# A change to a kernel

A Trainium2 kernel in raw Bass. Each change is traced through the code before it is run; then its result is given, and at the end why.

## The inputs

From the reference program:

~~~python
D_MODEL = 1024
BATCH = 1
SEQ = 2048
DEPTH = 1
DEC_BATCH = 1
DEC_SEQ = 32
PAST_LEN = 1024
CHUNK = 64
MIX_WIDTH = D_MODEL
SB_WIDTH = MIX_WIDTH // 2
SB_HEAD_DIM = 64
SB_HEADS = SB_WIDTH // SB_HEAD_DIM
POOL_WIDTH = MIX_WIDTH - SB_WIDTH
POOL_WINDOWS = (2, 4, 8, 16)
POOL_GROUPS = len(POOL_WINDOWS)
POOL_GC = POOL_WIDTH // POOL_GROUPS
POOL_HIST = max(POOL_WINDOWS) - 1
IN_WIDTH = 3 * SB_WIDTH + POOL_WIDTH
D_FF = -(-8 * D_MODEL // (3 * 256)) * 256
Q_BLOCK = 128
ALPHA = (2 * DEPTH) ** 0.25
BETA = (8 * DEPTH) ** -0.25
LN_EPS = 1e-5
kernel_name = "stickbreak_pool_hybrid_stream_step"
_drawn_inputs = setup_inputs
def setup_inputs(seed: int = 0) -> dict:
    key = jax.random.key(seed)
    ks = jax.random.split(key, 16)
    f32 = jnp.float32
    nrm = lambda k_, s: jax.random.normal(k_, s, f32)
    col_scale = jnp.concatenate([jnp.ones((2 * SB_WIDTH,), f32), jnp.full((SB_WIDTH,), BETA, f32),
                                 jnp.ones((POOL_WIDTH,), f32)])
    return {
        "x_prompt": nrm(ks[0], (BATCH, SEQ, D_MODEL)),
        "x_sample": nrm(ks[1], (DEC_BATCH, DEC_SEQ, D_MODEL)),
        "cache_k": nrm(ks[2], (DEC_BATCH, PAST_LEN, SB_HEADS, SB_HEAD_DIM)),
        "cache_v": nrm(ks[3], (DEC_BATCH, PAST_LEN, SB_HEADS, SB_HEAD_DIM)) * BETA,
        "state_pool": nrm(ks[4], (DEC_BATCH, POOL_HIST, POOL_WIDTH)),
        "w_in": nrm(ks[5], (D_MODEL, IN_WIDTH)) * (D_MODEL ** -0.5) * col_scale[None, :],
        "pool_w": nrm(ks[6], (POOL_GROUPS, POOL_GC, POOL_GC)) * (POOL_GC ** -0.5),
        "pool_scale": 1.0 + 0.02 * nrm(ks[7], (POOL_WIDTH,)),
        "w_out": nrm(ks[8], (MIX_WIDTH, D_MODEL)) * (MIX_WIDTH ** -0.5) * BETA,
        "ln1_g": 1.0 + 0.02 * nrm(ks[9], (D_MODEL,)),
        "ln1_b": 0.02 * nrm(ks[10], (D_MODEL,)),
        "w_gate": nrm(ks[11], (D_MODEL, D_FF)) * (D_MODEL ** -0.5),
        "w_up": nrm(ks[12], (D_MODEL, D_FF)) * (D_MODEL ** -0.5) * BETA,
        "w_down": nrm(ks[13], (D_FF, D_MODEL)) * (D_FF ** -0.5) * BETA,
        "ln2_g": 1.0 + 0.02 * nrm(ks[14], (D_MODEL,)),
        "ln2_b": 0.02 * nrm(ks[15], (D_MODEL,)),
    }
def setup_inputs(seed=0):
    import zlib
    import numpy as np
    out = dict(_drawn_inputs(seed))
    spreads = {}
    factors = {'cache_k': 20.968,
     'pool_scale': 22.05,
     'ln1_g': 2.813,
     'ln1_b': 2.873,
     'ln2_g': 8.238,
     'ln2_b': 8.231,
     'cache_v': 4.312}
    for name, (base, spread) in spreads.items():
        noise = np.random.default_rng([zlib.crc32(name.encode()), seed]).standard_normal(out[name].shape)
        drawn = base * np.exp(spread * noise) if base else spread * noise
        out[name] = __import__('jax').numpy.asarray(drawn.astype(out[name].dtype))
    for name, factor in factors.items():
        out[name] = (out[name] * factor).astype(out[name].dtype)
    return out
~~~

## The kernel

This version passes the check below. Parts that the changes do not touch are left out, as marked.

~~~python
import itertools
from collections import namedtuple
from contextlib import ExitStack, contextmanager
import concourse.bass as bass
from concourse import mybir
F32 = mybir.dt.float32
F32R = mybir.dt.float32r
ALU = mybir.AluOpType
ACT = mybir.ActivationFunctionType
P = 128
D = 1024
KD = D // P
SEQ = 2048
DEC = 32
# ... lines 15 to 29 left out
BLOCKS = 4
BT = 4
BW = BT * P
# ... lines 33 to 49 left out
ITEMS = list_items()
N = len(ITEMS)
BASE = [next(n for n in range(N) if ITEMS[n].block == b) for b in range(BLOCKS)] + [N]
def r32(ap):
    return ap.bitcast(F32)
def build(nc, x_prompt, x_sample, xT_prompt, xT_sample, cache_kT, cache_v, state_poolT, w_in, pool_w, pool_scaleT,
# ... lines 56 to 71 left out
    def sem(n):
        used.append(nc.alloc_semaphore(name=n))
        return used[-1]
    @contextmanager
    def phase():
        with ExitStack() as ctx:
# ... lines 78 to 81 left out
            with nc.Block() as block:
                @block.sync
                def _(sp):
# ... lines 85 to 89 left out
    def sb(ctx, n, shape, dt=F32):
        return ctx.enter_context(nc.sbuf_tensor(n, shape, dt))
    with top:
        passed = nc.alloc_semaphore(name="passed")
        bank = [top.enter_context(nc.psum_tensor(f"bank{i}", [P, 512], F32)) for i in range(8)]
# ... lines 95 to 100 left out
        with phase() as ctx:
            stream(nc, ctx, sem, sb, passed, bank, ident, ident_r, mask, mask_r, maskd_r, eps_t, qT_d, kT_d, kcT_d,
                   vp_d, vs_d, vc_d, mixT_d, xp, xs, xT_prompt, xT_sample, cache_kT, cv, state_poolT, w_in, pool_w,
                   pool_scaleT, w_out, ln1_g, ln1_b, w_gate, w_up, w_down, ln2_g, ln2_b, yp, ys, kp_out, vp_out, ks_out, vs_out, pp_out, ps_out)
def stream(nc, ctx, sem, sb, passed, bank, ident, ident_r, mask, mask_r, maskd_r, eps_t, qT_d, kT_d, kcT_d, vp_d, vs_d, vc_d,
           mixT_d, xp, xs, xT, xT_s, ckT, cv, state, w_in, pool_w, pool_scale, w_out, ln1_g, ln1_b, w_gate, w_up, w_down,
           ln2_g, ln2_b, yp, ys, kp_out, vp_out, ks_out, vs_out, pp_out, ps_out):
    XW = BW + DEC
    SAMPLE_ROWS, SAMPLE_COLS = slice(P - 2 * DEC, P - DEC), slice(XW + DEC - P, XW + DEC)
    LOW_ROWS, LOW_COLS = slice(P - DEC, P), slice(XW, XW + DEC)
# ... lines 111 to 114 left out
    PAIRS = FC // 2
# ... lines 116 to 121 left out
    stats, mv = sb(ctx, "stats", [P, BT + 1, 2, 6]), sb(ctx, "mv", [P, BT + 1, 2])
# ... lines 123 to 125 left out
        lo = sb(ctx, n, [P, *dims], F32R)
# ... lines 127 to 134 left out
    dw = [[sb(ctx, f"dw_hi{u}", [P, D], F32R), *twice(f"dw_lo{u}", (D,))] for u in range(2)]
    hT = [[sb(ctx, f"hT_hi{u}", [P, XW + DEC], F32R), *twice(f"hT_lo{u}", (XW,))] for u in range(2)]
    sb(ctx, "room", [P, ROOM // 4])
    room_end = nc.sbuf_base
    at = [0]
    def piece(n, dims, dt=F32R, rows=P):
        size = 4
        for x in dims:
            size *= x
        size = -(-size // 32) * 32
        at[0] += size
        assert at[0] <= ROOM
        return nc.alloc_sbuf_tensor_at(n, [rows, *dims], dt, offset=room_end - ROOM + at[0] - size)
    def again(n, dims, dt, rows=P):
        size = 4
        for d in dims:
            size *= d
        return nc.alloc_sbuf_tensor_at(n, [rows, *dims], dt, offset=room_end - ROOM + at[0] - size)
    k_st = [piece(f"k_st{u}", (BW,)) for u in range(RK)]
    v_st = [piece(f"v_st{u}", (BT, P)) for u in range(RV)]
    q_st = [piece(f"q_st{u}", (2, BW)) for u in range(2)]
    beta = [piece(f"beta{u}", (BW,), F32) for u in range(RB)]
    left = [piece(f"left{u}", (BW + 8,), F32) for u in range(RL)]
    aT = [[piece(f"aT{u}{j}", (BW,)) for j in range(2)] for u in range(2)]
    o_hi, o_lo = piece("o_hi", (BW,)), piece("o_lo", (BW,))
    o_t = again("o_t", (BW,), F32)
    o_top = nc.alloc_sbuf_tensor_at("o_top", [P, BW], F32, offset=room_end - ROOM + at[0] - 8 * BW)
    def rows_for(g):
        return slice(0, HD) if g % 2 == 0 else slice(HD, P)
    at[0] = 0
    mixT = [piece(f"mixT{j}", (KD, w)) for j, w in enumerate((XW + DEC, BW))]
    wo = []
    for u in range(2):
# ... lines 168 to 173 stand in the diff
        def tile(self, n, dims, dt=F32R, rows=P):
            size = 4
            for x in dims:
                size *= x
            t = nc.alloc_sbuf_tensor_at(n, [rows, *dims], dt, offset=self.at)
            self.at += -(-size // 32) * 32
            assert self.at <= self.end, n
            return t
# ... lines 182 to 186 left out
    slot3_room, acc_s_room = Places(gw3_from, 8 * KD * P), Places(acc_s_from, 4 * D)
    def staging(b, main, d_room, col_room):
        w, wide = (XW, S0 + DEC) if b == 0 else (BW, SEEN + BW)
        n = "first" if b == 0 else "later"
# ... lines 191 to 287 left out
    u_link, d_made, d_hi_done, d_lo_done = (sem(f"u_{n}") for n in ("link", "d", "d_hi", "d_lo"))
# ... lines 289 to 305 left out
    wo_hi, wo_lo, m_sums, m_added = (sem(n) for n in ("wo_hi", "wo_lo", "m_sums", "m_added"))
    bn, var, lnd, rs, centred, normed, shifted = (
        sem(f"n_{n}") for n in ("bn", "var", "ln", "rs", "centred", "normed", "shifted"))
    x_turned, x_hi, x_lo = (sem(f"x_{n}") for n in ("turned", "hi", "lo"))
    g_loaded = [sem(f"g_loaded{u}") for u in range(4)]
    d_loaded = [sem(f"d_loaded{u}") for u in range(2)]
    g_hi, g_lo, u_lo, d_hi, d_lo = (sem(n) for n in ("g_hi", "g_lo", "u_lo", "d_hi", "d_lo"))
    gate_up, sig, silu, prod, h_hi, h_lo, down, summed = (
        sem(f"f_{n}") for n in ("gate_up", "sig", "silu", "prod", "h_hi", "h_lo", "down", "sum"))
    y_stored, filled = sem("y_stored"), sem("filled")
    last_up, last_prod, last_hi, last_lo = (sem(f"last_{n}") for n in ("up", "prod", "hi", "lo"))
    folded = sem("folded")
    blank, made, cast = sem("c_blank"), sem("c_made"), sem("c_cast")
    gain_moved, end_normed, end_shifted = sem("end_gain"), sem("end_normed"), sem("end_shifted")
    GU_BANK, D_BANK, Z_BANK, T_BANK, O_BANK = 0, 2, 4, 6, 7
# ... lines 321 to 324 left out
    for n, it in enumerate(ITEMS):
# ... lines 326 to 343 left out
    for n, it in enumerate(ITEMS):
        if n == it.macro:
# ... lines 346 to 348 left out
            if it.first:
                last = max(m for m in range(N) if ITEMS[m].group == it.group)
# ... lines 351 to 356 left out
        it = ITEMS[u]
# ... lines 358 to 363 left out
        it = ITEMS[u]
# ... lines 365 to 372 left out
        return next(g for g, (lo, hi) in enumerate(SEGMENTS) if lo <= n < hi)
    def tiles_of(b):
        return BT + (b == BLOCKS - 1)
    def tile(b, t):
        return acc_s[:, :] if t == BT else acc[b % 2][:, t, :]
    def rows_of(t):
        return SAMPLE_ROWS if t == BT else slice(0, P)
    def cols_of(t):
        return SAMPLE_COLS if t == BT else slice(t * P, t * P + P)
    LEAD, PIECES = 13, 10
    MIX_SUM, MIX_ADD = LEAD + 3, LEAD + 4
    def mix_count(b):
        return 4 * sum(tiles_of(a) for a in range(b))
# ... lines 386 to 390 left out
    LN = [(1, 0), (1, 1), (2, 0), (1, 2), (2, 1), (1, 3), (2, 2), (2, 3)]
    ln_tiles = [sum(tiles_of(b) for _, b in LN[:i]) for i in range(len(LN) + 1)]
# ... lines 393 to 403 left out
        total, before = sum(weights), 0
# ... lines 405 to 418 left out
    def gu_bank(g, n):
        return bank[(GU_BANK if n == 0 else Z_BANK) + g]
    d_before = [2 * PAIRS * sum(tiles_of(a) for a in range(b)) for b in range(BLOCKS + 1)]
    def downs_done(b, p):
        return d_before[b] + 2 * tiles_of(b) * (p + 1)
# ... lines 424 to 428 left out
    with nc.Block() as block:
        @block.sync
        def _(sp):
# ... lines 432 to 451 left out
            def load_v(j):
# ... lines 453 to 460 left out
                if it.sample and it.first:
                    sp.dma_start(r32(slot[0:DEC, 0, :]), r32(vs_d[ld.head])).then_inc(v_loaded[ld.slot], 16)
# ... lines 463 to 529 left out
            def load_parameters(which, b):
                i = ln_index(which, b)
                if i:
                    sp.wait_ge(shifted, ln_tiles[i])
                for dst, src in zip((gain, bias), (ln1_g, ln1_b) if which == 1 else (ln2_g, ln2_b)):
                    sp.dma_start(dst[:], src.rearrange("(a n) -> a n", a=1).broadcast_to([P, D])).then_inc(par_loaded, 16)
# ... lines 536 to 555 left out
            def load_wo(b, c):
                if c >= 2:
                    sp.wait_ge(m_sums, mix_count(b) + (c - 1) * tiles_of(b))
                sp.dma_start(wo[c % 2][2][:], w_out[c])\
                  .then_inc(wo_loaded[c % 2], 16)
            def mixing(b, m):
# ... lines 562 to 579 left out
                if m == MIX_SUM + 4 * nt and b < BLOCKS - 1:
                    sp.wait_ge(m_sums, mix_count(b + 1))
                    begin_segment(b + 1)
            def background(slot):
                for kind, b, s in due.get(slot, ()):
                    (attention, mixing)[kind](b, s)
            def load_gate(L):
# ... lines 587 to 589 left out
                    sp.wait_ge(gate_up, L - 3)
                elif L < 3:
                    sp.wait_ge(p_done, NP - 2 + L)
                else:
                    for kind in (KEY, VALUE):
                        sp.wait_ge(col_stored[kind], col_stored_before(4 * BLOCKS))
# ... lines 596 to 602 stand in the diff
                else:
# ... lines 604 to 610 stand in the diff
                sp.dma_start(dst, tile(b, t)[rows_of(t), :]).then_inc(y_stored, 16)
            def load_w(n):
                kind, c = place(n)[1:]
                if n >= 3:
                    sp.wait_ge(p_done, n - 2)
                sp.dma_start(gw[(n + 2) % 3][2][:], w_in[W_COLUMN[kind] + c])\
# ... lines 617 to 626 left out
            def store_pair(n, dst, row):
                b, u = n // 16, pair_of(n)
                for j in range(2):
                    sp.dma_start(r32(dst[j, row:row + P, b * BW:(b + 1) * BW]), r32(qk[b][u][j][:, 0:BW]))\
                      .then_inc(parts_stored[u], 16)
                    if b == 0:
                        sp.dma_start(r32(dst[j, row:row + P, SEQ:TOK]), r32(qk[b][u][j][:, BW:XW]))\
# ... lines 634 to 641 left out
            def store_columns(n):
# ... lines 643 to 646 left out
                if b == 0:
                    sp.dma_start(dst_s[c * P:(c + 1) * P, :], col[b][kind][:, BW:XW]).then_inc(col_stored[kind], 16)
# ... lines 649 to 663 left out
            def load_cached_keys(t):
                if t:
                    sp.wait_ge(vc_lo, t)
                c, half = divmod(t, 2)
                sp.dma_start(kin[:], ckT[c * P:(c + 1) * P, half * SBW:(half + 1) * SBW]).then_inc(kc_loaded, 16)
            def store_cached_keys(t):
                sp.wait_ge(kc_lo, t + 1)
                c, half = divmod(t, 2)
# ... lines 672 to 764 left out
            for half in range(2):
                cols = slice(half * 512, half * 512 + 512)
                sp.wait_ge(end_shifted, half + 1)
# ... lines 768 to 772 left out
        def _(pe):
            def scores(n, heads):
# ... lines 775 to 778 left out
                if 0 in heads:
# ... lines 780 to 783 left out
                    if it.block >= 1 and n - BASE[it.block] < 4:
                        pe.wait_ge(m_added, mix_count(it.block))
                for h in heads:
# ... lines 787 to 790 left out
                    for j in range(2):
                        last = h == len(keys) - 1 and j == 1
# ... lines 793 to 865 left out
            def mixing(b, m):
# ... lines 867 to 875 left out
                if mix_count(b) + j >= 2:
                    pe.wait_ge(m_added, mix_count(b) + j - 1)
                products = ((0, 0), (0, 1), (1, 0))[0:2 if t == BT else 3]
# ... lines 879 to 882 left out
                x.then_inc(m_sums, 1)
            def background(slot):
                for kind, g, s in due.get(slot - FIRST_HEADS, ()):
                    if kind == ATTENTION:
                        first_heads(g, s)
                for kind, g, s in due.get(slot - 1, ()):
                    if kind == ATTENTION:
                        turning(g, s)
                for kind, b, s in due.get(slot, ()):
                    (attention, mixing)[kind](b, s)
            def turn_x(b, t):
                pe.wait_ge(shifted, ln_tiles[ln_index(1, b)] + t + 1)
                if b:
                    pe.wait_ge(prod, 2 * PAIRS * b)
                else:
                    pe.wait_ge(p_vlo, 4 * BLOCKS)
                    pe.wait_ge(pooled_lo, 4 * BLOCKS)
                pe.wait_ge(x_lo, XP + BT * b + t)
                for k in range(KD):
                    m = pe.transpose(bank[(GU_BANK if b else D_BANK) + k // 4][:, (k % 4) * P:(k % 4 + 1) * P],
                                     tile(b, t)[:, k * P:(k + 1) * P], ident[:, :])
                m.then_inc(x_turned, 1)
            def product(b, s):
# ... lines 906 to 908 left out
                first, w = parts[part]
# ... lines 910 to 915 left out
                hi, lo, _ = gw[(n + 2) % 3]
# ... lines 917 to 948 left out
            def gate(b, p, e, g, i):
                pair = PAIRS * b + p
                L = 4 * pair + 2 * e + g
                if i == 0:
# ... lines 953 to 957 left out
                    if p == 0 and e == 0 and g == 0:
                        pe.wait_ge(x_lo, XP + BT * b + tiles_of(b))
                parts = chunks(b)
                work = [(n, k) for n in range(len(parts)) for k in range(KD)]
                for n, k in work[2 * len(parts) * i:2 * len(parts) * (i + 1)]:
                    first, w = parts[n]
                    for s, (a, x) in enumerate(((0, 0), (0, 1), (1, 0))):
                        m = pe.matmul(gu_bank(g, n)[:, 0:w], gw[L % 4][a][:, k, :], x1T[x][:, k, first:first + w],
# ... lines 966 to 970 left out
            def first_gate_and_up(i):
                half, g = divmod(i // 2, 2)
                if i == 2:
                    turn_x(0, BT - 1)
                if i % 2 == 0 and half == 0:
                    pe.wait_ge((g_lo, u_lo)[g], 1)
                    pe.wait_ge(p_evicted[g], NP // 2)
                if i % 2 == 0:
                    pe.wait_ge(x_lo, XP + 2 * half + 2)
                cols = slice(half * (BW // 2), (half + 1) * (BW // 2))
                for k in range(i % 2 * (KD // 2), (i % 2 + 1) * (KD // 2)):
                    for s, (a, x) in enumerate(((0, 0), (0, 1), (1, 0))):
                        m = pe.matmul(gu_bank(g, 0)[:, cols], gw[g][a][:, k, :], x1T[x][:, k, cols],
# ... lines 984 to 1013 stand in the diff
                    S = PS * b + s
                    if S == 8:
                        pe.wait_ge(made, 2)
                        pe.wait_ge(cast, 8)
                    if b == BLOCKS - 1 and s in (PS - 4, PS - 2):
                        turn_x(0, (s - PS + 4) // 2)
# ... lines 1020 to 1024 left out
                    background(next(slot))
            turn_x(0, 2)
            for b in range(BLOCKS):
                for p in range(PAIRS):
                    if b + p == 0:
                        for i in range(8):
                            first_gate_and_up(i)
                            background(next(slot))
                    else:
                        for i in range(4):
                            gate(b, p, 0, 0, i)
# ... lines 1036 to 1054 stand in the diff
            def attention(g, s):
                lo, hi = SEGMENTS[g]
                u = lo + s - AT_V - 1
                if lo <= u < hi and closes_group(u):
                    og = ITEMS[u].group
                    act.wait_ge(av_done, u + 1)
# ... lines 1061 to 1063 left out
                    to, src = o_t[rows, :], bank[O_BANK][HD:P, :]
                    if ITEMS[u].sample:
                        to, src = o_t[rows, 0:P].rearrange("d (h t) -> d h t", h=4), own_heads(bank[O_BANK][HD:P, 0:DEC])
                    act.activation(to, src, ACT.Copy).then_inc(o_low, 1)
                u = lo + s - AT_HI
                if lo <= u < hi:
# ... lines 1070 to 1073 left out
                    act.activation(aT[u % 2][0][:, cols], bank[t_at[u]][:, cols], ACT.Copy).then_inc(aT_hi, 1)
                n = lo + s - AT_BETA
                if lo <= n < hi:
                    it = ITEMS[n]
                    z = bank[z_at[n]][:, 0:it.width]
# ... lines 1079 to 1082 left out
                    act.activation(beta[n % RB][:, 0:it.width], z, ACT.Sigmoid).then_inc(beta_done, 1)
                    act.activation(z, z, ACT.Sigmoid, scale=-1.0).then_inc(rest_done, 1)
                u = lo + s - AT_V - 2
                if lo <= u < hi and closes_group(u):
                    og, w = ITEMS[u].group, P if ITEMS[u].sample else BW
                    act.wait_ge(o_sum, og + 1)
                    act.activation(o_hi[rows_for(og), 0:w], o_t[rows_for(og), 0:w], ACT.Copy).then_inc(o_hi_done, 1)
            def deviation(i, tiles, op):
                act.wait_ge(var, ln_tiles[i] + tiles.stop)
                act.preload_act_table_set("natural_log_exp_and_others")
                reciprocal_root(i, tiles, op)
            def reciprocal_root(i, tiles, op):
                act.wait_ge(var, ln_tiles[i] + tiles.stop)
                act.wait_ge(normed, ln_tiles[i] + (tiles.start if i == len(LN) - 1 else 0))
# ... lines 1097 to 1100 left out
            def norm(i, t, op):
                x = tile(LN[i][1], t)
                act.wait_ge(rs, op + 1)
                act.wait_ge(centred, ln_tiles[i] + t + 1)
                act.activation(x, x, ACT.Copy, scale=rstd[:, t:t + 1]).then_inc(normed, 1)
            def mixing(b, m):
                nt = tiles_of(b)
                for c in range(4):
                    if m == (LEAD, LEAD + 1, MIX_SUM + 2 * nt - 1, MIX_SUM + 3 * nt - 1)[c]:
                        act.wait_ge(wo_loaded[c % 2], 16 * (2 * b + c // 2 + 1))
                        hi, _, raw = wo[c % 2]
                        act.activation(hi[:], raw[:], ACT.Copy).then_inc(wo_hi, 1)
                i = ln_index(1, b)
                if m == norm_step(b) - 1:
                    deviation(i, slice(0, nt), i)
# ... lines 1116 to 1120 left out
            def background(slot):
                for kind, b, s in due.get(slot, ()):
                    (attention, mixing)[kind](b, s)
            def second_norm(b, p, group, i):
                if b and (p, group, i) == (1, 0, 3):
                    deviation(ln_index(2, b - 1), slice(0, BT), ln_index(2, b - 1))
                if b and (p, group, i) in NORM_AT:
                    norm(ln_index(2, b - 1), NORM_AT.index((p, group, i)), ln_index(2, b - 1))
            def gate_hi(L):
                act.wait_ge(g_loaded[L % 4], 16 * (L // 4 + 1))
# ... lines 1131 to 1141 stand in the diff
                else:
                    for u in range(2):
# ... lines 1144 to 1156 stand in the diff
                for q in range(2):
                    src = bank[at + q][:, :].rearrange("p (k n) -> p k n", k=4)
                    m = act.activation(x1T[0][:, 4 * q:4 * q + 4, cols], src[:, :, rows_of(t)], ACT.Copy)
                m.then_inc(x_hi, 1)
            def weights_hi(n):
                act.wait_ge(w_loaded[(n + 2) % 3], 16 * (n // 3 + 1))
                hi, _, raw = gw[(n + 2) % 3]
                act.activation(hi[:], raw[:], ACT.Copy).then_inc(w_hi, 1)
            def pieces_hi(b, x):
# ... lines 1166 to 1171 left out
                act.activation(x1T[0][x_part(b, x)], x_raw(b, x), ACT.Copy).then_inc(x_hi, 1)
            def whole(n):
# ... lines 1174 to 1179 left out
                for src, cols in evictions(b, n):
                    m = act.activation(col[b][kind][:, cols], src, ACT.Copy)
# ... lines 1182 to 1244 left out
            def cached_keys_hi(t):
# ... lines 1246 to 1248 left out
                act.activation(kparts[:, 0, :], kin[:], ACT.Copy).then_inc(kc_hi, 1)
# ... lines 1250 to 1286 left out
            for b in range(BLOCKS):
                for p in range(PAIRS):
# ... lines 1289 to 1318 left out
                    for i in range(4):
                        background(next(slot))
# ... lines 1321 to 1327 left out
                if b < BLOCKS - 1:
                    for d in range(2 * BT):
                        background(next(slot))
# ... lines 1331 to 1334 left out
                        if d == 2 * BT - 2 and tiles_of(b + 1) > BT:
                            turned_hi(XP + BT * (b + 1) + BT, GU_BANK, BT)
                else:
                    for n, (first, w) in enumerate(chunks(b)):
                        if n == 0:
                            act.wait_ge(last_prod, 1)
# ... lines 1341 to 1347 stand in the diff
            for half in range(2):
                act.activation(bank[Z_BANK + half][:], gain[:, half * 512:half * 512 + 512], ACT.Copy).then_inc(gain_moved, 1)
            act.preload_act_table_set("natural_log_exp_and_others")
            for t in range(BT):
                reciprocal_root(last, slice(t, t + 1), last + t)
                norm(last, t, last + t)
            reciprocal_root(last, slice(BT, BT + 1), last + BT)
            act.wait_ge(rs, last + BT + 1)
            for half in range(2):
                x = acc_s[:, half * 512:half * 512 + 512]
                act.wait_ge(centred, ln_tiles[last] + BT + 1)
                act.activation(x, x, ACT.Copy, scale=rstd[:, BT:BT + 1]).then_inc(end_normed, 1)
        @block.vector
        def _(dve):
            def attention(g, s):
                lo, hi = SEGMENTS[g]
                u = lo + s - AT_V - 1
                if lo <= u < hi and closes_group(u):
# ... lines 1366 to 1370 left out
                    to, src = o_top[rows, :], bank[O_BANK][0:HD, :]
                    if ITEMS[u].sample:
                        to, src = o_top[rows, 0:P].rearrange("d (h t) -> d h t", h=4), own_heads(bank[O_BANK][0:HD, 0:DEC])
# ... lines 1374 to 1378 left out
                if lo <= u < hi:
                    cols = columns(u)
                    dve.wait_ge(aT_hi, u + 1)
                    dve.tensor_tensor(aT[u % 2][1][:, cols], bank[t_at[u]][:, cols], r32(aT[u % 2][0][:, cols]),
                                      ALU.subtract).then_inc(aT_lo, 1)
                n = lo + s - AT_LEFT
                if lo <= n < hi:
# ... lines 1386 to 1390 left out
                    dve.tensor_tensor_scan(out[:, 0:w][:, ::-1], bank[z_at[n]][:, 0:w][:, ::-1],
                                           zero_t[:, 0:1].broadcast_to([P, w]), out[:, w:w + 1],
                                           ALU.mult, ALU.max).then_inc(left_done, 1)
                u = lo + s - AT_V - 2
                if lo <= u < hi and closes_group(u):
                    og, w = ITEMS[u].group, P if ITEMS[u].sample else BW
                    dve.wait_ge(o_hi_done, og + 1)
# ... lines 1398 to 1409 stand in the diff
                x = tile(LN[i][1], t)
                if t == 0:
                    dve.wait_ge(par_loaded, 32 * (i + 1))
                dve.wait_ge(var, ln_tiles[i] + t + 1)
                dve.scalar_tensor_tensor(x, x, mv[:, t, 0:1], gain[:], ALU.subtract, ALU.mult).then_inc(centred, 1)
            def fold(done):
                dve.tensor_copy(low[SAMPLE_ROWS, :], acc_s[LOW_ROWS, :]).then_inc(folded, 1)
                dve.wait_ge(folded, done + 1)
            def add_fold(done):
                dve.tensor_tensor(acc_s[SAMPLE_ROWS, :], acc_s[SAMPLE_ROWS, :], low[SAMPLE_ROWS, :], ALU.add).then_inc(folded, 1)
                dve.wait_ge(folded, done + 2)
            def mixing(b, m):
                nt = tiles_of(b)
                for c in range(4):
                    if m == (LEAD + 1, LEAD + 2, MIX_SUM + 2 * nt - 1, MIX_SUM + 3 * nt - 1)[c]:
                        dve.wait_ge(wo_hi, 4 * b + c + 1)
                        hi, lo, raw = wo[c % 2]
                        dve.tensor_tensor(lo[:], raw[:], r32(hi[:]), ALU.subtract).then_inc(wo_lo, 1)
                j = m - MIX_ADD
                if 0 <= j < 4 * nt:
                    c, t = divmod(j, nt)
                    if j == 0:
                        dve.wait_ge(x_loaded, 16 * (BT * (b + 1) + (nt > BT)))
                    dve.wait_ge(m_sums, mix_count(b) + j + 1)
# ... lines 1434 to 1438 left out
                if 0 <= t < BT:
                    dve.wait_ge(m_added, mix_count(b) + 3 * nt + t + 1)
                    statistics(i, t)
                if 0 <= t - 1 < BT:
                    centre(i, t - 1)
                if nt > BT:
                    if t == BT:
                        dve.wait_ge(m_added, mix_count(b) + 4 * nt)
                        fold(0)
                    if t == BT + 1:
                        add_fold(0)
                        dve.memset(acc_s[LOW_ROWS, :], 0.0).then_inc(folded, 1)
                    if t == BT + 2:
                        dve.wait_ge(folded, 3)
                        statistics(i, BT)
                    if t == BT + 3:
                        centre(i, BT)
            def background(slot):
                for kind, b, s in due.get(slot, ()):
                    (attention, mixing)[kind](b, s)
            def gate_lo(L):
                dve.wait_ge(g_hi, L + 1)
                dve.tensor_tensor(gw[L % 4][1][:], gw[L % 4][2][:], r32(gw[L % 4][0][:]), ALU.subtract)\
                   .then_inc(g_lo, 1)
            def times_gate(b, p, e):
# ... lines 1464 to 1470 stand in the diff
                pair = PAIRS * b + p
# ... lines 1472 to 1489 stand in the diff
                index = downs_done(b, p - 1) + d
                dve.wait_ge(down, index + 1)
                x = tile(b, t)[:, half * 512:half * 512 + 512]
                if p == 0:
                    m = dve.scalar_tensor_tensor(x, x, ALPHA, bank[D_BANK + index % 2][:], ALU.mult, ALU.add)
                else:
                    dve.wait_ge(summed, index - 2 * tiles_of(b) + 1)
                    m = dve.tensor_tensor(x, bank[D_BANK + index % 2][:], x, ALU.add)
                m.then_inc(summed, 1)
            def second_norm(b, p, group, i):
                if b and (p, group, i) in STATS_AT:
                    t = STATS_AT.index((p, group, i))
                    dve.wait_ge(summed, d_before[b] - 2 * BT + 2 * t + 2)
                    statistics(ln_index(2, b - 1), t)
                if b and (p, group, i) in CENTRE_AT:
                    centre(ln_index(2, b - 1), CENTRE_AT.index((p, group, i)))
            def weights_lo(n):
                dve.wait_ge(w_hi, n + 1)
                hi, lo, raw = gw[(n + 2) % 3]
                dve.tensor_tensor(lo[:], raw[:], r32(hi[:]), ALU.subtract).then_inc(first_w_lo, 1)
# ... lines 1510 to 1530 left out
            def link(m):
                m.then_inc(u_link, 1)
                dve.wait_ge(u_link, next(links))
# ... lines 1534 to 1564 left out
            def cached_keys_lo(t):
                dve.wait_ge(kc_hi, t + 1)
                dve.tensor_tensor(kparts[:, 1, :], kin[:], r32(kparts[:, 0, :]), ALU.subtract).then_inc(kc_lo, 1)
            def pieces_lo(b, x):
                dve.wait_ge(x_hi, x_before(b) + x + 1)
                to = x_part(b, x)
                dve.tensor_tensor(x1T[1][to], x_raw(b, x), r32(x1T[0][to]), ALU.subtract).then_inc(x_lo, 1)
# ... lines 1572 to 1590 left out
            for b in range(BLOCKS):
                for s in range(PS):
# ... lines 1593 to 1598 left out
                    if S == 4:
# ... lines 1600 to 1603 left out
                        for h in range(4):
                            span = slice(DEC * h, DEC * h + DEC)
                            dve.tensor_copy(maskd_r[span, 0:DEC], mask[span, span]).then_inc(cast, 1)
# ... lines 1607 to 1627 left out
                    if (b, s - 1) in KC_AT:
                        cached_keys_lo(KC_AT.index((b, s - 1)))
# ... lines 1630 to 1634 left out
            turned_lo(XP + 2, D_BANK, 2)
            dve.wait_ge(pooled, 4 * BLOCKS)
            dve.memset(acc_s[:], 0.0).then_inc(filled, 1)
            for b in range(BLOCKS):
                for p in range(PAIRS):
                    pair = PAIRS * b + p
                    more = pair + 1 < PAIRS * BLOCKS
                    for i in range(4):
                        if pair == 0 and i == 2:
                            turned_lo(XP + 3, D_BANK, 3)
                        background(next(slot))
                        if i == 0 and p:
                            times_up(b, p - 1, 1)
                        if i == 2 and p:
                            hidden_lo(b, p - 1, 1)
                        if i == 3:
                            gate_lo(4 * pair + 2)
# ... lines 1652 to 1658 stand in the diff
                        second_norm(b, p, 1, i)
# ... lines 1660 to 1666 stand in the diff
                        background(next(slot))
                        if i == 0:
                            times_up(b, p, 0)
                        if i == 1 and more:
                            gate_lo(4 * pair + 4)
                        if i == 2:
                            hidden_lo(b, p, 0)
                        second_norm(b, p, 2, i)
                    for i in range(4):
                        background(next(slot))
# ... lines 1677 to 1679 left out
                if b < BLOCKS - 1:
                    for d in range(2 * BT):
                        background(next(slot))
# ... lines 1683 to 1687 left out
                        add_down(b, PAIRS - 1, d)
                        if d == 2 * BT - 2 and tiles_of(b + 1) > BT:
                            turned_lo(XP + BT * (b + 1) + BT, GU_BANK, BT)
                else:
                    dve.wait_ge(silu, 2 * PAIRS * BLOCKS)
                    for n, (first, w) in enumerate(chunks(b)):
                        cols = slice(first, first + w)
                        if n == 0:
# ... lines 1696 to 1716 stand in the diff
                    x = tile(b, t)[:, half * 512:half * 512 + 512]
                    m = dve.scalar_tensor_tensor(x, x, mv[:, t, 0:1], bank[Z_BANK + half][:], ALU.subtract, ALU.mult)
                m.then_inc(centred, 1)
            for half in range(2):
                x = acc_s[:, half * 512:half * 512 + 512]
                dve.wait_ge(end_normed, half + 1)
                dve.tensor_tensor(x, x, bias[:, half * 512:half * 512 + 512], ALU.add).then_inc(end_shifted, 1)
        @block.gpsimd
        def _(pool):
# ... lines 1726 to 1732 left out
            def attention(g, s):
# ... lines 1734 to 1737 left out
                if n < hi:
# ... lines 1739 to 1741 left out
                    if it.first:
                        if n == lo and lo:
                            pool.wait_ge(m_sums, mix_count(it.block))
# ... lines 1745 to 1757 left out
                if lo <= n < hi:
# ... lines 1759 to 1761 left out
                    pool.tensor_tensor(x[:, 0:w], x[:, 0:w], left[n % RL][:, 1:w + 1], ALU.mult).then_inc(a_done, 1)
            def affine(i, t):
                x, done = tile(LN[i][1], t), ln_tiles[i] + t
# ... lines 1765 to 1773 left out
            def mixing(b, m):
# ... lines 1775 to 1777 left out
                if t == BT - 1 and tiles_of(b) > BT:
                    affine(ln_index(1, b), BT)
            def second_norm(b, p, group, i):
                if b and (p, group, i) in SHIFT_AT:
                    affine(ln_index(2, b - 1), SHIFT_AT.index((p, group, i)))
            def up_lo(L):
                pool.wait_ge(g_hi, L + 1)
# ... lines 1785 to 1791 stand in the diff
            def weights_lo(n):
                pool.wait_ge(w_hi, n + 1)
                hi, lo, raw = gw[(n + 2) % 3]
                pool.tensor_tensor(lo[:], raw[:], r32(hi[:]), ALU.subtract).then_inc(w_lo, 1)
            links = itertools.count(1)
            def link(m):
                m.then_inc(ladder_link, 1)
                pool.wait_ge(ladder_link, next(links))
            def ladder_step(n, x):
                b, kind, c = place(n)
                here, end = colu[b], S0 + DEC if b == 0 else SEEN + BW
# ... lines 1803 to 1820 left out
            def cached_values(t):
# ... lines 1822 to 1826 left out
                pool.tensor_tensor(vparts_c[:, :, 1, :], src, r32(vparts_c[:, :, 0, :]), ALU.subtract).then_inc(vc_lo, 1)
# ... lines 1828 to 1875 left out
            last = ln_index(2, BLOCKS - 1)
# ... lines 1877 to 1896 left out
def kernel(**inputs):
# ... lines 1898 to 1903 left out
    for name, laid in _laid_out(**{k: _np.asarray(v) for k, v in inputs.items()}).items():
        a = _np.ascontiguousarray(laid)
        arrays[f"in_{name}_dram"] = a
        args.append(nc.dram_tensor(f"in_{name}_dram", a.shape, _mybir.dt.from_np(a.dtype), kind="ExternalInput").ap())
    for i, shape in enumerate(_OUTS):
        args.append(nc.dram_tensor(f"out_{i}_dram", shape, _mybir.dt.float32, kind="ExternalOutput").ap())
# ... lines 1910 to 1917 left out
~~~

## The check

Each version is built for the chip and then run in the instruction-level simulator with its race detector on. The run must end, and the outputs must be finite and agree with the reference within bounds. A version can fail by a data race, a semaphore race, a deadlock, NaN or inf, wrong values, a read of memory that it has not written, or a refusal by the build. The simulator fills memory that was never written with NaN and refuses most reads of bytes that still belong to an earlier tile.

## Change 1, to the kernel above

~~~diff
--- before.py
+++ after.py
@@ -168,6 +168,21 @@
         hi, lo = piece(f"wo_hi{u}", (KD, QW)), piece(f"wo_lo{u}", (KD, QW))
         wo.append([hi, lo, again(f"wo_raw{u}", (KD, QW), F32)])
     low = nc.alloc_sbuf_tensor_at("low_rows", [P, D], F32, offset=room_end - ROOM)
+    at[0] = 4 * D
+    dw_last, hT_last = [], []
+    for u in range(2):
+        hi, lo = piece(f"dw_last_hi{u}", (D,)), piece(f"dw_last_lo{u}", (D,))
+        dw_last.append([hi, lo, again(f"dw_last_raw{u}", (D,), F32)])
+        hi, lo = piece(f"hT_last_hi{u}", (XW + DEC,)), piece(f"hT_last_lo{u}", (XW,))
+        hT_last.append([hi, lo, again(f"hT_last_raw{u}", (XW,), F32)])
+    def is_last(b, p):
+        return b == BLOCKS - 1 and p == PAIRS - 1
+    def is_packed(b, p):
+        return b == BLOCKS - 1 and p < PAIRS - 2
+    def hid(b, p):
+        return hT_last if is_last(b, p) else hT
+    def dws(b, p):
+        return dw_last if is_last(b, p) else dw
     class Places:
         def __init__(self, start, size):
             self.at, self.end = start, start + size
@@ -596,7 +611,10 @@
                     sp.wait_ge(vc_stored, 16 * CT)
                 sp.dma_start(gw[L % 4][2][:], (w_gate, w_up)[g][f]).then_inc(g_loaded[L % 4], 16)
             def load_down(b, p):
-                if p:
+                if is_last(b, p):
+                    sp.wait_ge(m_sums, mix_count(BLOCKS))
+                    sp.wait_ge(folded, 2)
+                elif p:
                     sp.wait_ge(down, downs_done(b, p - 1))
                 elif b:
                     sp.wait_ge(down, downs_done(b - 1, PAIRS - 1))
@@ -604,7 +622,7 @@
                     all_stored(BLOCKS - 1)
                 for e in range(2):
                     f = 2 * p + e
-                    sp.dma_start(dw[e][2][:], w_down[f * P:(f + 1) * P, :]).then_inc(d_loaded[e], 16)
+                    sp.dma_start(dws(b, p)[e][2][:], w_down[f * P:(f + 1) * P, :]).then_inc(d_loaded[e], 16)
             def store_y(b, t):
                 sp.wait_ge(shifted, ln_tiles[ln_index(2, b)] + t + 1)
                 dst = ys if t == BT else yp[b * BW + t * P:b * BW + (t + 1) * P, :]
@@ -984,30 +1002,46 @@
                                       start=k == 0 and s == 0, stop=k == KD - 1 and s == 2)
                 if half and i % 2:
                     m.then_inc(gate_up, 1)
+            def down_products(b, p, d, index, first, last):
+                t, half = divmod(d, 2)
+                products = ((0, 0), (0, 1), (1, 0))
+                if t == BT:
+                    products = ((0, 0), (0, 1)) if is_packed(b, p) else ((0, 0), (1, 0), (0, 1))
+                for e in range(2):
+                    for a, w in products:
+                        cols = slice(XW + DEC - P, XW) if a and t == BT else cols_of(t)
+                        m = pe.matmul(bank[D_BANK + index % 2][0:cols.stop - cols.start, :], hid(b, p)[e][a][:, cols],
+                                      dws(b, p)[e][w][:, half * 512:half * 512 + 512],
+                                      start=first and e + a + w == 0, stop=last and e == 1 and (a, w) == products[-1])
+                return m
             def downs(b, p, d):
                 pair = PAIRS * b + p
-                t, half = divmod(d, 2)
                 index = downs_done(b, p - 1) + d
-                final = pair == PAIRS * BLOCKS - 1
                 if d == 0:
                     pe.wait_ge(d_lo, 2 * pair + 2)
-                    if final:
-                        pe.wait_ge(h_lo, 2 * pair + 1)
-                        pe.wait_ge(last_lo, 1)
-                if d == (4 if final else 0):
                     pe.wait_ge(h_lo, 2 * pair + 2)
                 if index >= 2:
                     pe.wait_ge(summed, index - 1)
-                products = ((0, 0), (0, 1), (1, 0))
-                if t == BT:
-                    products = ((0, 0), (0, 1)) if p < PAIRS - 1 else ((0, 0), (1, 0), (0, 1))
-                for e in range(2):
-                    for a, w in products:
-                        cols = slice(XW + DEC - P, XW) if a and t == BT else cols_of(t)
-                        m = pe.matmul(bank[D_BANK + index % 2][0:cols.stop - cols.start, :], hT[e][a][:, cols],
-                                      dw[e][w][:, half * 512:half * 512 + 512],
-                                      start=e + a + w == 0, stop=e == 1 and (a, w) == products[-1])
-                m.then_inc(down, 1)
+                down_products(b, p, d, index, True, True).then_inc(down, 1)
+            def last_downs():
+                b, p = BLOCKS - 1, PAIRS - 2
+                pair = PAIRS * b + p
+                base = downs_done(b, p - 1)
+                for d0 in range(0, 2 * tiles_of(b), 2):
+                    for d in (d0, d0 + 1):
+                        if d == 0:
+                            pe.wait_ge(d_lo, 2 * pair + 2)
+                            pe.wait_ge(h_lo, 2 * pair + 2)
+                        pe.wait_ge(summed, base + d - 1)
+                        down_products(b, p, d, base + d, True, False)
+                    for d in (d0, d0 + 1):
+                        if d == 0:
+                            pe.wait_ge(d_lo, 2 * pair + 4)
+                            pe.wait_ge(h_lo, 2 * pair + 3)
+                            pe.wait_ge(last_lo, 1)
+                        if d == 4:
+                            pe.wait_ge(h_lo, 2 * pair + 4)
+                        down_products(b, p + 1, d, base + d, False, True).then_inc(down, 1)
             slot = itertools.count()
             for b in range(BLOCKS):
                 for s in range(PS):
@@ -1036,19 +1070,22 @@
                             background(next(slot))
                     if p:
                         for d in range(2 * tiles_of(b)):
-                            downs(b, p - 1, d)
+                            if not is_last(b, p):
+                                downs(b, p - 1, d)
                             background(next(slot))
                     for e, g in ((0, 1), (1, 0), (1, 1)) if b + p else ((1, 0), (1, 1)):
                         for i in range(4):
                             gate(b, p, e, g, i)
                             background(next(slot))
+                if b == BLOCKS - 1:
+                    last_downs()
+                    continue
                 for d in range(2 * tiles_of(b)):
-                    if b < BLOCKS - 1:
-                        background(next(slot))
-                        if d % 2 == 0:
-                            turn_x(b + 1, d // 2)
+                    background(next(slot))
+                    if d % 2 == 0:
+                        turn_x(b + 1, d // 2)
                     downs(b, PAIRS - 1, d)
-                    if d == 2 * BT - 2 and b < BLOCKS - 1 and tiles_of(b + 1) > BT:
+                    if d == 2 * BT - 2 and tiles_of(b + 1) > BT:
                         turn_x(b + 1, BT)
         @block.scalar
         def _(act):
@@ -1131,11 +1168,14 @@
                 act.activation(gw[L % 4][0][:], gw[L % 4][2][:], ACT.Copy).then_inc(g_hi, 1)
             def down_hi(pair, e):
                 act.wait_ge(d_loaded[e], 16 * (pair + 1))
-                act.activation(dw[e][0][:], dw[e][2][:], ACT.Copy).then_inc(d_hi, 1)
+                hi, _, raw = dws(*divmod(pair, PAIRS))[e]
+                act.activation(hi[:], raw[:], ACT.Copy).then_inc(d_hi, 1)
             def sigmoid(b, p, e):
                 pair = PAIRS * b + p
                 act.wait_ge(gate_up, 4 * pair + 2 * e + 1)
-                if p:
+                if is_last(b, p):
+                    act.wait_ge(m_sums, mix_count(BLOCKS))
+                elif p:
                     act.wait_ge(down, downs_done(b, p - 1))
                 elif b:
                     act.wait_ge(down, downs_done(b - 1, PAIRS - 1))
@@ -1144,13 +1184,13 @@
                         act.wait_ge(parts_stored[u], stored_before[u][-1])
                     act.wait_ge(v_stored, v_stored_before(4 * BLOCKS))
                 for n, (first, w) in enumerate(chunks(b)):
-                    m = act.activation(hT[e][2][:, first:first + w], gu_bank(0, n)[:, 0:w], ACT.Sigmoid)
+                    m = act.activation(hid(b, p)[e][2][:, first:first + w], gu_bank(0, n)[:, 0:w], ACT.Sigmoid)
                 m.then_inc(sig, 1)
             def hidden_hi(b, p, e):
                 pair = PAIRS * b + p
                 w = XW if b == BLOCKS - 1 else BW
                 act.wait_ge(prod, 2 * pair + e + 1)
-                act.activation(hT[e][0][:, 0:w], hT[e][2][:, 0:w], ACT.Copy).then_inc(h_hi, 1)
+                act.activation(hid(b, p)[e][0][:, 0:w], hid(b, p)[e][2][:, 0:w], ACT.Copy).then_inc(h_hi, 1)
             def turned_hi(done, at, t):
                 act.wait_ge(x_turned, done - XP + 1)
                 cols = cols_of(t) if t < BT else slice(BW, XW)
@@ -1341,7 +1381,7 @@
                         else:
                             act.wait_ge(prod, 2 * PAIRS * BLOCKS)
                         cols = slice(first, first + w)
-                        act.activation(hT[1][0][:, cols], hT[1][2][:, cols], ACT.Copy).then_inc((last_hi, h_hi)[n], 1)
+                        act.activation(hid(BLOCKS - 1, PAIRS - 1)[1][0][:, cols], hid(BLOCKS - 1, PAIRS - 1)[1][2][:, cols], ACT.Copy).then_inc((last_hi, h_hi)[n], 1)
             last = ln_index(2, BLOCKS - 1)
             act.wait_ge(par_loaded, 32 * (last + 1))
             act.wait_ge(prod, 2 * PAIRS * BLOCKS)
@@ -1398,12 +1438,15 @@
                     rows = rows_for(og)
                     dve.tensor_tensor(o_lo[rows, 0:w], o_t[rows, 0:w], r32(o_hi[rows, 0:w]), ALU.subtract)\
                        .then_inc(o_lo_done, 1)
+            def half_statistics(i, t, half):
+                return dve.bn_stats(stats[:, t, half, :], tile(LN[i][1], t)[:, half * 512:half * 512 + 512])
             def statistics(i, t):
-                b, x = LN[i][1], ln_tiles[i] + t
                 for half in range(2):
-                    m = dve.bn_stats(stats[:, t, half, :], tile(b, t)[:, half * 512:half * 512 + 512])
+                    m = half_statistics(i, t, half)
                 m.then_inc(bn, 1)
-                dve.wait_ge(bn, x + 1)
+                aggregate(i, t)
+            def aggregate(i, t):
+                dve.wait_ge(bn, ln_tiles[i] + t + 1)
                 dve.sem_inc(passed, 1)
                 dve.bn_aggr(mv[:, t, :], stats[:, t, :, :].rearrange("p a b -> p (a b)")).then_inc(var, 1)
             def centre(i, t):
@@ -1464,7 +1507,7 @@
                 pair = PAIRS * b + p
                 dve.wait_ge(sig, 2 * pair + e + 1)
                 for n, (first, w) in enumerate(chunks(b)):
-                    h = hT[e][2][:, first:first + w]
+                    h = hid(b, p)[e][2][:, first:first + w]
                     m = dve.tensor_tensor(h, gu_bank(0, n)[:, 0:w], h, ALU.mult)
                 m.then_inc(silu, 1)
             def times_up(b, p, e):
@@ -1472,18 +1515,18 @@
                 dve.wait_ge(gate_up, 4 * pair + 2 * e + 2)
                 dve.wait_ge(silu, 2 * pair + e + 1)
                 for n, (first, w) in enumerate(chunks(b)):
-                    h = hT[e][2][:, first:first + w]
+                    h = hid(b, p)[e][2][:, first:first + w]
                     m = dve.tensor_tensor(h, gu_bank(1, n)[:, 0:w], h, ALU.mult)
                 m.then_inc(prod, 1)
             def hidden_lo(b, p, e):
                 pair = PAIRS * b + p
                 w = XW if b == BLOCKS - 1 else BW
                 dve.wait_ge(h_hi, 2 * pair + e + 1)
-                packed = b == BLOCKS - 1 and p < PAIRS - 1
+                packed = is_packed(b, p)
                 w = BW if packed else w
-                m = dve.tensor_tensor(hT[e][1][:, 0:w], hT[e][2][:, 0:w], r32(hT[e][0][:, 0:w]), ALU.subtract)
+                m = dve.tensor_tensor(hid(b, p)[e][1][:, 0:w], hid(b, p)[e][2][:, 0:w], r32(hid(b, p)[e][0][:, 0:w]), ALU.subtract)
                 if packed:
-                    m = dve.tensor_tensor(hT[e][0][:, LOW_COLS], hT[e][2][:, BW:XW], r32(hT[e][0][:, BW:XW]), ALU.subtract)
+                    m = dve.tensor_tensor(hid(b, p)[e][0][:, LOW_COLS], hid(b, p)[e][2][:, BW:XW], r32(hid(b, p)[e][0][:, BW:XW]), ALU.subtract)
                 m.then_inc(h_lo, 1)
             def add_down(b, p, d):
                 t, half = divmod(d, 2)
@@ -1652,7 +1695,8 @@
                         second_norm(b, p, 0, i)
                     if p:
                         for d in range(2 * tiles_of(b)):
-                            add_down(b, p - 1, d)
+                            if not is_last(b, p):
+                                add_down(b, p - 1, d)
                             background(next(slot))
                     for i in range(4):
                         background(next(slot))
@@ -1660,7 +1704,7 @@
                         if i == (1 if pair else 3):
                             times_gate(b, p, 0)
                         if i == 2 and b == BLOCKS - 1 and p == PAIRS - 1:
-                            dve.wait_ge(summed, downs_done(b, PAIRS - 2))
+                            dve.wait_ge(summed, downs_done(b, PAIRS - 3))
                             fold(3)
                             add_fold(3)
                     for i in range(4):
@@ -1696,21 +1740,23 @@
                             dve.wait_ge(last_up, 1)
                         else:
                             dve.wait_ge(gate_up, 4 * PAIRS * BLOCKS)
-                        dve.tensor_tensor(hT[1][2][:, cols], gu_bank(1, n)[:, 0:w], hT[1][2][:, cols], ALU.mult)\
+                        dve.tensor_tensor(hid(BLOCKS - 1, PAIRS - 1)[1][2][:, cols], gu_bank(1, n)[:, 0:w], hid(BLOCKS - 1, PAIRS - 1)[1][2][:, cols], ALU.mult)\
                            .then_inc((last_prod, prod)[n], 1)
                         if n == 0:
                             dve.wait_ge(last_hi, 1)
                         else:
                             dve.wait_ge(h_hi, 2 * PAIRS * BLOCKS)
-                        dve.tensor_tensor(hT[1][1][:, cols], hT[1][2][:, cols], r32(hT[1][0][:, cols]), ALU.subtract)\
+                        dve.tensor_tensor(hid(BLOCKS - 1, PAIRS - 1)[1][1][:, cols], hid(BLOCKS - 1, PAIRS - 1)[1][2][:, cols], r32(hid(BLOCKS - 1, PAIRS - 1)[1][0][:, cols]), ALU.subtract)\
                            .then_inc((last_lo, h_lo)[n], 1)
             b = BLOCKS - 1
             last = ln_index(2, b)
             for t in range(BT + 1):
                 for half in range(2):
-                    add_down(b, PAIRS - 1, 2 * t + half)
-                dve.wait_ge(summed, downs_done(b, PAIRS - 2) + 2 * t + 2)
-                statistics(last, t)
+                    add_down(b, PAIRS - 2, 2 * t + half)
+                    dve.wait_ge(summed, downs_done(b, PAIRS - 3) + 2 * t + half + 1)
+                    m = half_statistics(last, t, half)
+                m.then_inc(bn, 1)
+                aggregate(last, t)
                 dve.wait_ge(gain_moved, 2)
                 dve.wait_ge(var, ln_tiles[last] + t + 1)
                 for half in range(2):
@@ -1785,7 +1831,8 @@
                 pool.tensor_tensor(gw[L % 4][1][:], gw[L % 4][2][:], r32(gw[L % 4][0][:]), ALU.subtract).then_inc(u_lo, 1)
             def down_lo(pair, e):
                 pool.wait_ge(d_hi, 2 * pair + e + 1)
-                pool.tensor_tensor(dw[e][1][:], dw[e][2][:], r32(dw[e][0][:]), ALU.subtract).then_inc(d_lo, 1)
+                hi, lo, raw = dws(*divmod(pair, PAIRS))[e]
+                pool.tensor_tensor(lo[:], raw[:], r32(hi[:]), ALU.subtract).then_inc(d_lo, 1)
             def background(slot):
                 for kind, b, s in due.get(slot, ()):
                     (attention, mixing)[kind](b, s)
~~~

### Trace

1. The hunks in order.
 - Setup: four buffer sets `dw_last`, `hT_last` placed in the room from offset 4*D; helpers `is_last`, `is_packed`, `hid`, `dws`.
 - sync: `load_down` for the last pair waits on `m_sums` and `folded` instead of `down`.
 - tensor: `down_products`, `last_downs`; the last two pairs share one PSUM group per (t, half).
 - scalar: `down_hi`, `sigmoid`, `hidden_hi` and the tail use the new buffers; `sigmoid` of the last pair waits on `m_sums`.
 - vector: `statistics` split; `is_packed` ends one pair earlier; `fold(3)` waits for `PAIRS - 3`; the tail adds only `PAIRS - 2`.
 - gpsimd: `down_lo` uses `dws`.

2. Placement. XW = 544. `dw_last_hi` and `dw_last_lo` take 4096 bytes each, `hT_last_hi` 576*4 = 2304, `hT_last_lo` 2176. One u is 12672 bytes, so the area is 4096 to 29440. `mixT0` is 8*576*4 = 18432 bytes and `mixT1` is 16384, together 0 to 34816, inside the room. The `wo` pieces start at 34816 and are not touched. `low` is 0 to 4096 and is not touched. Each raw view has the size of its lo piece and sits on it exactly, so lo = raw - hi is an in-place subtraction, as with `wo`.

3. Do the new writes collide with room users? The whole new area lies under `mixT`, read by TensorE in mixing. `sp.wait_ge(m_sums, mix_count(BLOCKS))` waits for the final mixing matmul of block 3; the Trainium skill's TensorE page says matmuls start and complete in program order, so all earlier mixing reads are complete as well. Attention pieces under the same bytes had already given way to `mixT`. `sigmoid` makes the same wait before ACT writes `hT_last`. DVE follows through `sig`, GpSimd through `d_hi`. No later segment loads the room after block 3. This closes.

4. Does the last pair overwrite live data of pair 9 (D_FF = 2816, FC = 22, PAIRS = 11, last p = 10)? Pair 9 uses `hT` and `dw`, pair 10 `hT_last` and `dw_last`. Nothing writes `hT` or `dw` after pair 9, so holding them until `last_downs` is safe, and dropping the `down` waits in `sigmoid` and `load_down` removes no needed buffer protection.

5. Who writes `hT_last_hi` columns 544 to 575? For t = BT, `cols_of` gives SAMPLE_COLS = 448 to 575, and products (0,0) and (0,1) read the hi piece there. `hidden_hi` writes 0:XW and the tail writes the chunks; pair 10 is not packed, so LOW_COLS are not written under that name. Which bytes are these? For u = 0: 12288 + 2176 = 14464 to 14591, inside `mixT0`, at k = 6, columns 160 to 191, written for the token columns. For u = 1: 24960 + 2176 = 27136, inside `mixT1` at k = 4, columns 128 to 159, also token columns that the mixing of block 3 used. They are finite, written bytes in raw addresses, not released pool tiles. They drive only output rows 96 to 127.

6. Are those rows used? They are LOW_ROWS of `acc_s`. `fold(3)` runs at i == 2 of pair 10, group 1, before the combined sums are added on the same DVE program. Later, LOW_ROWS is normalised as garbage, but the final stores to `ys` take SAMPLE_ROWS of `acc_s` only. The original last pair had the same kind of residue there. The value is finite and not stored.

7. Packing. `is_packed` holds for p < 9. Pair 9 is therefore unpacked: `hidden_lo` writes lo 0:544, and the products are (0,0),(1,0),(0,1), with a = 1 columns 448 to 543 into 96 rows. LOW_COLS of `hT` keep pair 8's packed lo; this again reaches only rows 96 to 127. `fold(3)` waits for `downs_done(b, 8)`, whose adds DVE performs during pair 9. Consistent: every packed contribution is folded and no unpacked one.

8. `last_downs`: base = downs_done(3, 8). d = 0 waits summed >= base - 1, d = 1 waits base, d = 2 waits base + 1, d = 9 waits base + 8; always the sum at index - 2, the last user of that bank. Within d0, banks alternate by index % 2, so two open groups stand in different banks. start is set only on e = 0, (0,0) of pair 9, which spans all 128 rows at t = BT; pair 10 has no start and accumulates; stop falls on its last product. The PSUM rule on `first_mm` is kept.

9. Counts there. d_lo 2*pair + 2 and + 4 are pairs 9 and 10. h_lo 2*pair + 3 is e = 0 of pair 10, `last_lo` the first chunk of e = 1, h_lo + 4 the second chunk from d = 4, as before. `down` rises ten times, base + 1 to base + 10. `add_down(b, 9, d)` waits index + 1 and reads `bank[D_BANK + index % 2]`. Its `summed` guard refers to pair 8. Nothing printed still waits for downs_done(3, 10).

10. Statistics: each half waits summed >= base + 2t + half + 1 before `bn_stats`, the second half increments `bn`, and `aggregate` waits on `bn`. The `bn` and `var` counts are the same as before.

11. Deadlock? PE runs all gates of pair 10 without pair 9's downs. DVE skips the matching adds; `background(next(slot))` stays, so slot counts hold. `fold(3)` needs only pair 8. In place of the `down` wait, ACT's sigmoid needs only `m_sums`, complete earlier. No cycle in the printed lines.

12. `d_loaded[e]` is shared by consecutive loads. Could pair 10's load be in flight while ACT waits 16*(pair + 1) for pair 9? The old wait on `down` ordered this; the new waits on `m_sums` and `folded` do not. What remains are SP's `load_gate` waits (`gate_up` at L - 3) between the two loads, against the place of `down_hi` in ACT's program. Both call sites are in lines left out, so the question stays open; the DMA page warns that a shared semaphore with two loads in flight is unsafe.

13. `folded` >= 2 on SP counts only DVE's own ordered increments, made in mixing of block 3, so it neither races nor hangs.

14. Weighing: buffers, banks and counts close. The riskiest new access is the read of `hT_last_hi` LOW_COLS, closed by finite earlier `mixT` bytes and by the SAMPLE_ROWS store. The one open risk is `d_loaded` in step 12, a possible semaphore race not shown by printed lines. The forecast is a pass with that reservation.

Verdict before the run: it passes the check (chance of passing: 64 in 100).

### Result

The version failed with a semaphore race.

~~~text
SemaphoreRace: SP (I-2174) increments semaphore 201:d_loaded0 from 688 to 704 and is not ordered after Activation (I-23549)'s wait for it >= 688, which can be met by SP (I-2164) (incremented it to 688) and also by this update: on hardware the wait may pass after either.
~~~

## Why change 1 failed

Another version passed the same check. Against the failing version:

~~~diff
--- before.py
+++ after.py
@@ -614,6 +614,7 @@
                 if is_last(b, p):
                     sp.wait_ge(m_sums, mix_count(BLOCKS))
                     sp.wait_ge(folded, 2)
+                    sp.wait_ge(d_hi, 2 * (PAIRS * b + p))
                 elif p:
                     sp.wait_ge(down, downs_done(b, p - 1))
                 elif b:
@@ -1009,7 +1010,7 @@
                     products = ((0, 0), (0, 1)) if is_packed(b, p) else ((0, 0), (1, 0), (0, 1))
                 for e in range(2):
                     for a, w in products:
-                        cols = slice(XW + DEC - P, XW) if a and t == BT else cols_of(t)
+                        cols = slice(XW + DEC - P, XW) if t == BT and not is_packed(b, p) else cols_of(t)
                         m = pe.matmul(bank[D_BANK + index % 2][0:cols.stop - cols.start, :], hid(b, p)[e][a][:, cols],
                                       dws(b, p)[e][w][:, half * 512:half * 512 + 512],
                                       start=first and e + a + w == 0, stop=last and e == 1 and (a, w) == products[-1])
~~~

`load_down` raises `d_loaded[e]` by 16 per pair, and `down_hi` waits for `16 * (pair + 1)`. With 44 pairs, 688 = 16*43 is the wait for pair 42, and 704 = 16*44 is the load of pair 43, for which `is_last` holds.

The change replaces that load's `sp.wait_ge(down, downs_done(b, p - 1))` by waits on `m_sums` and `folded`. Both are met by block 3's mixing and say nothing of pair 42's weights. The old wait did: pair 42's `downs` waits `d_lo`, `down_lo` waits `d_hi`, and `d_hi` follows ACT's wait on `d_loaded`. Without it SP may issue pair 43's load before ACT has passed 688.

The rule behind the message: an increment that a wait did not count must be ordered after that wait, or after the increments that the wait counted.

`sp.wait_ge(d_hi, 2 * (PAIRS * b + p))` asks for 86, both halves of pairs 0 to 42, so ACT is past both waits. That cures it. The second hunk only drops columns 544 to 575 of the hi piece from the reads at `t == BT` in unpacked pairs; it orders nothing on `d_loaded`, so it is no part of this cure.

A chip could be harmed: the Trainium skill's DMA page reports that with two DMAs on one semaphore, the later one's engine completions can fill the count before the earlier has landed. ACT would then round a partly stale `dw` raw tile. How often the loads overlap in time was not run.

The trace in hindsight. Step 12 found the place: "The old wait on `down` ordered this; the new waits on `m_sums` and `folded` do not." It then rested on `load_gate`'s `gate_up` waits as a possible substitute, and step 14 ranked the matter as "a possible semaphore race not shown by printed lines" and forecast a pass. The printed lines showed the loss: the dropped wait was the only printed chain from ACT's `d_loaded` wait back to SP, and the waits on `m_sums` and `folded` are met in block 3's mixing. The gates themselves need no `d_loaded`, so `gate_up` could help only through program order on ACT, or on GpSimd after `down_lo`, which was assumed possible rather than established.

Step 4 erred in its scope: "removes no needed buffer protection" holds for `dw` and `hT`, but the same wait also kept successive increments of `d_loaded[e]` apart, and a separate buffer does not. Step 12's reading of the DMA page was right and should have decided the forecast. The numbers of step 4 (11 pairs per block) recount correctly. Steps 5 and 14 counted the read of `hT_last_hi` columns 544 to 575 as closed, although nothing writes them under that name and the check refuses a read of bytes that still belong to an earlier tile. The passing version no longer makes that read; whether it would have failed alone was not run.

To carry over. When a load moves to a fresh buffer and its old wait is dropped but it keeps the same DMA semaphore, check that some wait still orders it after the consumer's wait for the previous load, or after the increments which that wait counts, since the dropped wait may have ordered increments as well as guarded bytes.
